# A change to a kernel

A Trainium2 kernel in raw Bass. Each change is traced through the code before it is run; then its result is given, and at the end why.

## The inputs

From the reference program:

~~~python
D_MODEL = 2048
BATCH = 1
SEQ = 256
DEPTH = 1
N_MIXERS = 3
PLE_DIM = 256
NORM_EPS = 1e-6
NEG_INF = -1e30
TINY = 1e-30
Q_BLOCK = 128
N_BUCKETS = 32
BUCKET_MAX_DIST = 2048
N_BIAS_HEADS = 16
LRU_WIDTH = D_MODEL
LRU_BLOCKS = 8
LRU_BLOCK_W = LRU_WIDTH // LRU_BLOCKS
CONV_W = 4
LRU_C = 8.0
DIL_PATTERNS = ((128, 1), (512, 4), (2048, 16))
N_DIL = len(DIL_PATTERNS)
DIL_HEADS = 16
DIL_HEAD_DIM = 64
DIL_WIDTH = DIL_HEADS * DIL_HEAD_DIM
DIL_IN_COLS = N_DIL * 3 * DIL_WIDTH + DIL_WIDTH
NSA_HEADS = 16
NSA_KV_GROUPS = 4
NSA_REP = NSA_HEADS // NSA_KV_GROUPS
NSA_HEAD_DIM = 128
NSA_WIDTH = NSA_HEADS * NSA_HEAD_DIM
NSA_KV_WIDTH = NSA_KV_GROUPS * NSA_HEAD_DIM
CMP_BLOCK = 32
CMP_STRIDE = 16
CMP_HIDDEN = 512
SEL_BLOCK = 64
SEL_TOPK = 16
WIN = 512
SEL_QCHUNK = 16
FORCE_BONUS = 1e4
NSA_SPLITS = (NSA_WIDTH,) + (NSA_KV_WIDTH,) * 6 + (3 * NSA_HEADS, NSA_WIDTH)
NSA_IN_COLS = sum(NSA_SPLITS)
N_BRANCHES = 3
POOL_WINDOWS = (2, 4, 8, 16)
N_POOL_GROUPS = 4
def setup_inputs(seed=0):
    out = dict(first_inputs(seed))
    for name, value in second_inputs(seed + 1).items():
        if name != "x":
            out[name + "_2"] = value
    return out
def setup_inputs(seed=0):
    import zlib
    import numpy as np
    out = dict(_drawn_inputs(seed))
    spreads = {}
    factors = {'a_b_r': 32.078, 'a_b_i': 8.0, 'pool_scale_2': 3.157, 'rel_bias_2': 2.752}
    for name, (base, spread) in spreads.items():
        noise = np.random.default_rng([zlib.crc32(name.encode()), seed]).standard_normal(out[name].shape)
        drawn = base * np.exp(spread * noise) if base else spread * noise
        out[name] = jnp.asarray(drawn.astype(out[name].dtype))
    for name, factor in factors.items():
        out[name] = (out[name] * factor).astype(out[name].dtype)
    return out
~~~

## The kernel

This version passes the check below. Parts that the changes do not touch are left out, as marked.

~~~python
from contextlib import ExitStack
import numpy as np
import concourse.bass as bass
from concourse import mybir
F32 = mybir.dt.float32
F32R = mybir.dt.float32r
BF16 = mybir.dt.bfloat16
ALU = mybir.AluOpType
ACT = mybir.ActivationFunctionType
AX_X = mybir.AxisListType.X
P = 128
T = 256
D = 2048
KT = D // P
EPS = 1e-6
CONV_W = 4
LRU_C = 8.0
PLE = 256
POOL_WINDOWS = (2, 4, 8, 16)
# ... lines 20 to 22 left out
HEADS = 8
HD = 128
KV_HEADS = 2
GROUP = HEADS // KV_HEADS
IDX_HEADS = 16
IDX_DIM = 64
# ... lines 29 to 38 left out
WCOLS = 1024
CHUNK = 512
N_STAGE = 4
N_SPLIT = 4
AHEAD = N_SPLIT - 1
C_POOL, C_UCONV, C_CGATE, C_BGATE, C_Q, C_KV, C_QI, C_KI, C_WI = (
    0, 1024, 2048, 3072, 4096, 5120, 5632, 6656, 6720)
TAIL = IDX_DIM + IDX_HEADS
# ... lines 47 to 50 left out
VEC_COLS = 0
# ... lines 52 to 56 left out
CST_COLS = 3 * P + 4 * PAD_POOL + 1
def shape_constants():
    cst = np.zeros((P, CST_COLS), np.float32)
    cst[:, 0:P] = np.eye(P)
    cst[:, P:2 * P] = np.eye(P)[::-1]
    cst[0:IDX_DIM, 2 * P:3 * P] = np.tile(np.eye(IDX_DIM), 2)
# ... lines 63 to 75 left out
class Queue:
    def __init__(self, done):
        self.items = []
        self.done = done
        self.count = 0
    def put(self, make, after=(), signal=True):
        if signal:
            self.count += 1
        self.items.append((make, [t for t in after if t is not None], (self.done, 1) if signal else None))
        return (self.done, self.count) if signal else None
    def put_dma(self, make, sem, after=()):
        sem[1] += 16
        self.items.append((make, [t for t in after if t is not None], (sem[0], 16)))
        return (sem[0], sem[1])
    def play(self, engine):
        seen = {}
        for make, after, inc in self.items:
            for sem, value in after:
                if seen.get(sem.name, 0) < value:
                    engine.wait_ge(sem, value)
                    seen[sem.name] = value
            if make is None:
                continue
            ins = make(engine)
            if inc:
                ins.then_inc(inc[0], inc[1])
class Tile:
    def __init__(self, loads, cols, products, needs):
        self.loads = loads
        self.cols = cols
        self.products = products
        self.needs = needs
def build(nc, x_in, p_in, vec_in, cst_in, ahead_in, onehot_in, table_in, rev_dram,
          ple_proj, ple_gate, a_in, a_r, a_i, a_out, w_in, w_tail, pool_w, w_branch, w_gate, w_out, w_up, w_down,
          out):
    with ExitStack() as ctx:
        def sem(name):
            return ctx.enter_context(nc.semaphore(name))
        cursor = [(nc.sbuf_base + 63) // 64 * 64]
# ... lines 115 to 124 left out
        stage = fixed("stage", [P, N_STAGE, WCOLS])
        w_hi = fixed("w_hi", [P, N_SPLIT, WCOLS], F32R)
        w_lo = fixed("w_lo", [P, N_SPLIT, WCOLS], F32R)
        vec = fixed("vec", [P, VEC_COLS])
        cst = fixed("cst", [P, CST_COLS])
        ones = fixed("ones", [P, P])
        ident_b = fixed("ident_b", [P, P], BF16)
        tmp = [fixed(f"tmp{i}", [P, 2 * T]) for i in range(4)]
# ... lines 133 to 141 left out
        dummy = fixed("dummy", [P, 1])
# ... lines 143 to 146 left out
        def pair(name, kts, offset, offset_lo=None):
            lo_at = offset + kts * T * 4 if offset_lo is None else offset_lo
            return at(name + "_hi", [P, kts, T], F32R, offset), at(name + "_lo", [P, kts, T], F32R, lo_at)
        u1_hi, u1_lo = pair("u1", KT, region_a)
# ... lines 151 to 160 left out
        xb = at("xb", [P, 4, T + CONV_W - 1], F32, o)
# ... lines 162 to 164 left out
        xc = at("xc", [P, 4, T], F32, o + 2048)
# ... lines 166 to 171 left out
        bias = at("bias", [P, HEADS, T], F32, region_c)
# ... lines 173 to 189 left out
        gates = at("gates", [P, 4, T], F32, o + 14336)
# ... lines 191 to 193 left out
        conv_y = at("conv_y", [P, 4, T], F32, y_base + 4096)
        conv_u = at("conv_u", [P, 4, T], F32, y_base + 8192)
        d_hi = at("d_hi", [P, 4, T], F32R, y_base + 12288)
        acc = [[ctx.enter_context(nc.psum_tensor(f"acc{s}{b}", [P, 2, T], F32)) for b in range(2)] for s in range(2)]
        misc = [ctx.enter_context(nc.psum_tensor(f"misc{i}", [P, 2 * T], F32)) for i in range(4)]
        sp_q = Queue(None)
        scalar = Queue(sem("scalar_done"))
# ... lines 201 to 207 stand in the diff
        bias_in = [sem("bias_in"), 0]
        out_done = [sem("out_done"), 0]
        def act(out, in_, func, after=(), bias=None, scale=None, accum=None):
            kw = {}
            if bias is not None:
                kw["bias"] = bias
            if scale is not None:
                kw["scale"] = scale
            if accum is not None:
                kw["accum_out"] = accum
            return scalar.put(lambda e: e.activation(out, in_, func, **kw), after)
        def tt(out, a, b, op, after=()):
            return vector.put(lambda e: e.tensor_tensor(out, a, b, op), after)
        def ts(out, a, s1, s2, op0, op1, after=()):
            if s2 is None:
                return vector.put(lambda e: e.tensor_scalar(out, a, s1, None, op0), after)
            return vector.put(lambda e: e.tensor_scalar(out, a, s1, s2, op0, op1), after)
        def stt(out, a, s, b, op0, op1, after=()):
            return vector.put(lambda e: e.scalar_tensor_tensor(out=out, in0=a, scalar=s, in1=b, op0=op0, op1=op1), after)
        def vec_do(make, after=()):
            return vector.put(make, after)
        def mm(out, lhs, rhs, start, stop, after=(), signal=False):
            return tensor.put(lambda e: e.matmul(out, lhs, rhs, start=start, stop=stop, skip_group_check=True),
                              after, signal)
        def v_of(name, i):
            return vec[:, VEC[name][0] + i:VEC[name][0] + i + 1]
        def c_of(name):
            return cst[:, CST[name][0]:CST[name][0] + CST[name][1]]
        def as32(ap):
            return ap.bitcast(F32)
        def split(hi, lo, src, after=()):
            t_hi = act(hi, src, ACT.Copy, after)
            return tt(lo, src, as32(hi), ALU.subtract, [t_hi])
        tiles = []
# ... lines 242 to 247 stand in the diff
                fn()
            else:
                job(now[0] + delay, fn)
        def job(step, fn):
            jobs.setdefault(step, []).append(fn)
# ... lines 253 to 279 stand in the diff
        def chunk_tiles(s, w, c0, act_hi, act_lo, ready, kts, k0=0):
            got_tiles = []
            per = WCOLS // CHUNK
            for i in range(0, kts, per):
# ... lines 284 to 298 stand in the diff
                        [t for dk in range(per) for t in ready(k0 + i + dk)]
                got_tiles.append(Tile([((0, WCOLS), per, src)], WCOLS, products, needs))
            return got_tiles
        def chunk(w, c0, act_hi, act_lo, ready, epilogue, kts, k0=0):
            s = chunk_no[0] % 2
            chunk_no[0] += 1
            tiles.extend(chunk_tiles(s, w, c0, act_hi, act_lo, ready, kts, k0))
            job(len(tiles) - 1, lambda: epilogue(s))
        def chunk_pair(first, second, between=None):
            sets = (chunk_no[0] % 2, (chunk_no[0] + 1) % 2)
            chunk_no[0] += 2
            a, b = (chunk_tiles(s, *q_[:5], q_[6]) for s, q_ in zip(sets, (first, second)))
            for n, tile in enumerate(t_ for pair_ in zip(a, b) for t_ in pair_):
                if between and n == between[0]:
                    between[1]()
                tiles.append(tile)
            job(len(tiles) - 2, lambda: first[5](sets[0]))
            job(len(tiles) - 1, lambda: second[5](sets[1]))
        def block_tile(w, n0, banks, act_hi, act_lo, needs, epilogue):
            src = w[n0:n0 + 2].rearrange("b (k p) d -> p (b k) d", p=P)
            def products(hi, lo):
                got = []
                for b in range(2):
                    for e in range(2):
                        for kk in range(2):
                            kt = 2 * b + kk
                            c = kt * 256 + e * P
                            o_ = banks[b][:, e, :]
                            wh, wl = hi[:, c:c + P], lo[:, c:c + P]
                            got += [(o_, wh, act_hi[:, kt, :], kk == 0 and e == 0, False),
                                    (o_, wh, act_lo[:, kt, :], False, False),
                                    (o_, wl, act_hi[:, kt, :], False, kk == 1)]
                return got
            tiles.append(Tile([((0, WCOLS), 4, src)], WCOLS, products, needs))
            job(len(tiles) - 1, epilogue)
        def evacuated(s, tokens):
            bank_free[s] = list(tokens)
        norm = {}
        misc_free = [None] * 4
        tmp_free = [[] for _ in range(4)]
        def flat(ap):
            return ap.rearrange("p k t -> p (k t)")
        def both(rstd):
            return rstd[:, :].unsqueeze(1).broadcast_to([P, 2, T])
        def square_sums(bank, parts, after, first=True, last=True):
            todo = [(part, t_) for part in parts for t_ in range(TOK_TILES)]
            for i, (part, t_) in enumerate(todo):
                t = mm(misc[bank][:, T + t_:T + t_ + 1], part[:, t_ * P:(t_ + 1) * P], ones[:, 0:1],
                       first and i == 0, last and i >= len(todo) - TOK_TILES, list(after) + [misc_free[bank]],
                       signal=i == len(todo) - 1)
            return t
        def rms(bank, after):
            t = act(rstd_col[:, :], misc[bank][:, T:T + TOK_TILES], ACT.Sqrt, after, bias=c_of("eps"), scale=1.0 / D)
            t = vec_do(lambda e: e.reciprocal(rstd_col[:, :], rstd_col[:, :]), [t])
            t = tt(rstd_diag[:, :, :], c_of("ident").unsqueeze(1).broadcast_to([P, TOK_TILES, P]),
                   rstd_col[:, :].unsqueeze(2).broadcast_to([P, TOK_TILES, P]), ALU.mult, [t])
            return mm(misc[bank][:, 0:T], ones[:, :], flat(rstd_diag[:, :, :]), True, True, [t], signal=True)
        def rms_u(after, readers):
            t = act(rstd_u[:, :], misc[0][:, 0:T], ACT.Copy, [rms(0, after)] + readers)
# ... lines 358 to 364 stand in the diff
                t = stt(lo[:, kt + d, :], x[:, kt + d, :], v_of(gain, kt + d), as32(hi[:, kt + d, :]), ALU.mult,
                        ALU.subtract, [got[d]])
# ... lines 367 to 381 stand in the diff
                t = tt(z_, z2_, e_, ALU.mult, [t])
                tt(z2_, z_, z_, ALU.mult, [t])
                state["series"] = vec_do(lambda e: e.memset(s_, 1.0 / 17), [])
            def term(odd):
                t = tt(s_, s_, z2_, ALU.mult, [state["series"]])
                state["series"] = ts(s_, s_, 1.0 / odd, None, ALU.add, None, [t])
            def result():
                t = tt(s_, s_, z_, ALU.mult, [state["series"]])
                t = ts(e_, lam, -1.0, 0.0, ALU.mult, ALU.max, [t])
                t = stt(z_, s_, 2.0, e_, ALU.mult, ALU.add, [t])
                t = ts(decay, z_, LRU_C, None, ALU.mult, None, [t])
                state["decay"] = ts(neg_decay, z_, -LRU_C, None, ALU.mult, None, [t])
            job(step, argument)
            odds = range(15, 0, -2)
            for n, odd in enumerate(odds):
                job(step + 1 + n, lambda odd=odd: term(odd))
            job(step + 1 + len(odds), result)
        decay, neg_decay = sp[:, 2, :], sp[:, 3, :]
        u1_ready = {}
        state = {}
        sq = {"t": None}
# ... lines 403 to 409 stand in the diff
            if j == 0:
                sq["t"] = vec_do(lambda e: e.tensor_copy(squares[:, :], b[:, :]), [t])
            else:
                sq["t"] = tt(squares[:, :], squares[:, :], b[:, :], ALU.add, [t, sq["t"]])
# ... lines 414 to 420 stand in the diff
            job(j + 3, lambda j=j: first_squares(j))
        job(12, first_rms)
        softplus(16)
        xc_ready, h_ready, xb_free = {}, {}, {}
        def xb_epilogue(c):
            def go(s):
                got = [tt(xb[:, 2 * b:2 * b + 2, CONV_W - 1:], acc[s][b][:, :, :], both(rstd_u), ALU.mult,
                          [tile_done[-1], state["rstd0"], t_xb_pad] + xb_free.get(c - 1, [])) for b in range(2)]
                evacuated(s, got)
                state["xb", c] = got
                if c == 0:
# ... lines 432 to 457 stand in the diff
                           [tile_done[-1]] + h_ready.get(c - 1, []), bias=v_of(name, 4 * c + j)) for j in range(4)]
                misc_free[n] = misc_free[n + 1] = got[3]
                state[key] = got[3]
                if key == "i":
                    state["xc_read"] = tile_done[-1]
                    plan_scan(c)
            banks = [misc[n + b][:, :].rearrange("p (k t) -> p k t", k=2) for b in range(2)]
            block_tile(w, 2 * c, banks, xc_hi, xc_lo, lambda: [xc_ready[c], misc_free[n], misc_free[n + 1]], go)
        def plan_scan(c):
            def decays():
                for j in range(4):
                    act(a_buf[:, j, :], r_buf[:, j, :], ACT.Exp, [state["r"], state["decay"]],
                        scale=neg_decay[:, 4 * c + j:4 * c + j + 1])
            def tanhs():
                for j in range(4):
                    state["a"] = act(t_buf[:, j, :], r_buf[:, j, :], ACT.Tanh, [state["xc_read"]],
                                     scale=decay[:, 4 * c + j:4 * c + j + 1])
# ... lines 475 to 497 left out
        def gate_epilogue(c):
            def go(s):
                ys = [y[:, 4 * c + 2 * b:4 * c + 2 * b + 2, :] for b in range(2)]
                got = [tt(ys[b], acc[s][b][:, :, :], both(rstd_u), ALU.mult, [tile_done[-1], state["rstd0"]])
                       for b in range(2)]
# ... lines 503 to 528 left out
        def add_squares(src, after, first):
            t = act(tmp[2][:, :], src, ACT.Square, list(after) + tmp_free[2])
            if first:
                sq["t"] = vec_do(lambda e: e.tensor_copy(squares[:, :], tmp[2][:, :]), [t, sq["t"]])
            else:
                sq["t"] = tt(squares[:, :], squares[:, :], tmp[2][:, :], ALU.add, [t, sq["t"]])
            tmp_free[2] = [sq["t"]]
            return t
        def all_squares():
            return [squares[:, 0:T], squares[:, T:2 * T]]
        def y_gained(s, b, c, gain, after):
            for d in range(2):
                kt = 4 * c + 2 * b + d
                t = act(y[:, kt, :], acc[s][b][:, d, :], ACT.Copy, after, scale=v_of(gain, kt))
            return t
        def y_epilogue(c, gain):
            def go(s):
                got = []
                for b in range(2):
                    y_gained(s, b, c, gain, [tile_done[-1], y_ready.get(KT // 2 - 1)])
                    got.append(add_squares(flat(acc[s][b][:, :, :]), [], c == 0 and b == 0))
                evacuated(s, got)
# ... lines 551 to 561 stand in the diff
                t_rstd = rms(1, [t_sum])
                got = [y_gained(s, b, 3, gain, []) for b in range(2)]
                state["y"] = got[1]
                evacuated(s, got)
                then(t_rstd)
            return go
        def residual_pair(j, t_rstd, after=()):
            b = tmp[j % 2]
            row = misc[1][:, 0:T].unsqueeze(1).broadcast_to([P, 2, T])
            t = tt(b[:, :].rearrange("p (k t) -> p k t", k=2), y[:, 2 * j:2 * j + 2, :], row, ALU.mult,
                   [t_rstd] + list(after) + tmp_free[j % 2])
            misc_free[1] = t
            t = tt(flat(x[:, 2 * j:2 * j + 2, :]), flat(x[:, 2 * j:2 * j + 2, :]), b[:, :], ALU.add, [t])
            tmp_free[j % 2] = [t]
# ... lines 576 to 578 left out
        def load_p():
            state["p32"] = scalar.put_dma(lambda e: e.dma_start(p32[:, :], p_in), p_in_sem, [tile_done[-1], y_ready[7]])
# ... lines 581 to 589 left out
        p_in_sem = [sem("p_in"), 0]
# ... lines 591 to 651 left out
        def bias_rev():
            t = mm(misc[1][0:HEADS, 0:REV], table[:, :], onehot[:, :], True, True, [state["late"], misc_free[1]],
                   signal=True)
# ... lines 655 to 660 left out
        def tail_chunk(epilogue):
            s = chunk_no[0] % 2
            chunk_no[0] += 1
            per = KT // 2
            for k0 in range(0, KT, per):
                src = w_tail[:, k0:k0 + per, :]
                def products(hi, lo, k0=k0):
                    got = []
                    for dk in range(per):
                        kt = k0 + dk
                        c = slice(dk * TAIL, (dk + 1) * TAIL)
                        o_ = acc[s][0][0:TAIL, 0, :]
                        xh, xl = u2_hi[:, kt, :], u2_lo[:, kt, :]
                        got += [(o_, hi[:, c], xh, kt == 0, False), (o_, hi[:, c], xl, False, False),
                                (o_, lo[:, c], xh, False, kt == KT - 1)]
                    return got
                def needs(k0=k0):
                    return (list(bank_free[s]) if k0 == 0 else []) + [t for d in range(per) for t in ready_u2(k0 + d)]
                tiles.append(Tile([((0, per * TAIL), per, src)], per * TAIL, products, needs))
            job(len(tiles) - 1, lambda: epilogue(s))
        def tail_epilogue(s):
            kiwi = tmp[3][:, 0:T]
            t = tt(kiwi[0:TAIL, :], acc[s][0][0:TAIL, 0, :], rstd_u[0:TAIL, :], ALU.mult,
                   [tile_done[-1], state["rstd2"]] + tmp_free[3])
            evacuated(s, [t])
            def spread():
                t1 = mm(misc[1][:, 0:T], cst[0:IDX_DIM, CST["twice"][0]:CST["twice"][0] + P], kiwi[0:IDX_DIM, :],
                        True, True, [t, misc_free[1]], signal=True)
                for t_ in range(TOK_TILES):
                    t2 = mm(misc[2][:, t_ * IDX_HEADS:(t_ + 1) * IDX_HEADS], kiwi[0:TAIL, t_ * P:(t_ + 1) * P],
                            cst[0:TAIL, IDX_DIM:TAIL], True, True, [t, misc_free[2]], signal=True)
                tmp_free[3] = [t2]
                state["ki"] = misc_free[1] = act(ki[:, :], misc[1][:, 0:T], ACT.Copy, [t1])
                state["wi"] = misc_free[2] = act(wi[:, :, :].rearrange("p t h -> p (t h)"),
                                                 misc[2][:, 0:TOK_TILES * IDX_HEADS], ACT.Copy, [t2],
                                                 scale=IDX_HEADS ** -0.5)
            soon(1, spread)
        def copy_epilogue(dst, j0, key, scale=1.0):
# ... lines 699 to 704 left out
        def kv_chunk():
            s = chunk_no[0] % 2
            chunk_no[0] += 1
            for i in range(0, KT, 2):
                src = w_in[i * P:(i + 2) * P, C_KV:C_KV + CHUNK].rearrange("(k p) n -> p k n", p=P)
                def products(hi, lo, i=i):
                    got = []
                    for dk in range(2):
                        kt = i + dk
                        xh, xl = u2_hi[:, kt, :], u2_lo[:, kt, :]
                        for j in range(KV_HEADS):
                            c = dk * CHUNK + j * HD
                            o_ = acc[s][0][:, j, :]
                            wh, wl = hi[:, c:c + HD], lo[:, c:c + HD]
                            got += [(o_, wh, xh, kt == 0 and j == 0, False), (o_, wh, xl, False, False),
                                    (o_, wl, xh, False, kt == KT - 1)]
                        for t_ in range(TOK_TILES):
                            c = dk * CHUNK + KV_HEADS * HD
                            o_ = acc[s][1][:, t_, :]
                            tok = slice(t_ * P, (t_ + 1) * P)
                            wh, wl = hi[:, c:c + KV_HEADS * HD], lo[:, c:c + KV_HEADS * HD]
                            got += [(o_, xh[:, tok], wh, kt == 0 and t_ == 0, False), (o_, xl[:, tok], wh, False, False),
                                    (o_, xh[:, tok], wl, False, kt == KT - 1)]
                    return got
                tiles.append(Tile([((0, WCOLS), 2, src)], WCOLS, products,
                                  lambda i=i: (list(bank_free[s]) if i == 0 else []) + ready_u2(i)))
            def epilogue(s=s):
                t1 = tt(k[:, :, :], acc[s][0][:, :, :], both(rstd_u), ALU.mult, [tile_done[-1]])
                for t_ in range(TOK_TILES):
                    t2 = act(v[:, t_, :], acc[s][1][:, t_, :], ACT.Copy, [tile_done[-1], state["rstd2"]],
                             scale=rstd_col[:, t_:t_ + 1])
                evacuated(s, [t1, t2])
                state["k"], state["v"] = t1, t2
            job(len(tiles) - 1, epilogue)
# ... lines 739 to 742 left out
        def score_dots(n, t_, heads, nk):
            for i, h in enumerate(heads):
                bank = score_banks(n)[h % 2]
                lo_p = (h % 2) * IDX_DIM
                tok = mm(misc[bank][:, i // 2 * nk:(i // 2 + 1) * nk],
                         qi[lo_p:lo_p + IDX_DIM, h // 2, t_ * P:(t_ + 1) * P],
                         ki[lo_p:lo_p + IDX_DIM, 0:nk], True, True, [state["qi"], state["ki"], misc_free[bank]],
                         signal=i == len(heads) - 1)
# ... lines 751 to 766 left out
        def topk_round(t_, r, nk):
            src = score[:, t_, 0:nk] if r == 0 else left[:, 0:nk]
# ... lines 769 to 774 left out
        def a_logits(n, t_, heads, nk):
            for i, h in enumerate(heads):
                o_ = misc[1][:, i * nk:(i + 1) * nk]
# ... lines 778 to 781 left out
                tok = mm(o_, ident_b[:, :], mask[:, t_, 0:nk], False, True, [state["mask"], state["identb"]],
                         signal=i == len(heads) - 1)
# ... lines 784 to 805 left out
        def a_turn(n, t_, heads, nk):
            for b in range(4):
                dst, src = misc[2][:, b * P:(b + 1) * P], prob[n % 2][:, b * P:(b + 1) * P]
                tok = tensor.put(lambda e, dst=dst, src=src: e.transpose(dst, src, c_of("ident")),
                                 [unit[n], misc_free[2]], b == 3)
# ... lines 811 to 817 left out
        def a_values(n, t_, heads, nk):
            kb = nk // P
            for i, h in enumerate(heads):
                g = h // GROUP
                for b in range(kb):
                    tok = mm(misc[3][:, i * P:(i + 1) * P], v[:, b, g * HD:(g + 1) * HD],
                             prob_t[n % 2][:, i * kb + b, :], b == 0, b == kb - 1, [unit[n], state["v"], misc_free[3]],
                             signal=i == len(heads) - 1 and b == kb - 1)
            unit["prob_t_free", n % 2] = tok
            unit[n] = tok
        def a_out_split(n, t_, heads, nk):
            g, h0 = len(heads), heads[0]
            src = misc[3][:, 0:g * P].rearrange("p (g q) -> p g q", g=g)
            hi, lo = (b_[:, h0:h0 + g, t_ * P:(t_ + 1) * P] for b_ in (o_hi, o_lo))
# ... lines 832 to 834 left out
        def plan_attention(step):
            n = 0
            for t_, per, nk in ((0, 4, P), (1, 2, T)):
                for h in range(0, IDX_HEADS, per):
                    hh = list(range(h, h + per))
                    for d, fn in enumerate((score_dots, score_relu, score_add)):
# ... lines 841 to 849 left out
                    step += 1
                job(step - 1, lambda t_=t_, nk=nk: topk_mask(t_, nk))
            units = [(0, list(range(h, h + 4)), P) for h in range(0, HEADS, 4)] + \
                    [(1, list(range(h, h + 2)), T) for h in range(0, HEADS, 2)]
            stages = (a_logits, a_max, a_exp, a_norm, a_turn, a_turned, a_values, a_out_split)
            return units, stages, step
# ... lines 856 to 862 stand in the diff
        tail_chunk(tail_epilogue)
        score_step = len(tiles) + 1
        for c in range(2):
            chunk(w_in, C_Q + c * CHUNK, u2_hi, u2_lo, ready_u2, copy_epilogue(q, 4 * c, "q", HD ** -0.5), KT)
        kv_chunk()
        kv_end = len(tiles) - 1
        units, stages, attn_step = plan_attention(score_step)
        attn_step = max(attn_step, kv_end) + 1
        order = [units[2], units[3], units[0], units[4], units[5], units[1]]
        n_units = len(order)
        GAP = 3
        for n, (t_, hh, nk) in enumerate(order):
            for d, fn in enumerate(stages):
# ... lines 876 to 899 left out
        def window_sums(c, g, t):
            w_ = POOL_WINDOWS[2 * c + g]
            window["src"], window["t"], window["n"] = pool_u[:, 2 * g:2 * g + 2, :], t, 0
            def double(have):
                n, src, t = window["n"], window["src"], window["t"]
                dst = tmp[n % 2][:, :].rearrange("p (k t) -> p k t", k=2)
# ... lines 906 to 1014 left out
        mix = {}
        def gate_chunk(n, c):
            def go(s):
# ... lines 1018 to 1020 left out
                def sigmoids():
                    for j in range(4):
                        t = act(gates[:, j, :], gates[:, j, :], ACT.Sigmoid, [got[j // 2]],
                                bias=v_of("b_gate", n * KT + 4 * c + j))
# ... lines 1025 to 1027 left out
        def up_chunk(n, c, hi, lo, k0, ready):
            def go(s):
                got = []
                for b in range(2):
                    j = 4 * c + 2 * b
                    g = flat(gates[:, 2 * b:2 * b + 2, :])
                    ys = flat(y[:, j:j + 2, :])
                    if n == 0:
                        got.append(tt(ys, flat(acc[s][b][:, :, :]), g, ALU.mult,
                                      [tile_done[-1], mix["gates"], mix["y_free"]]))
# ... lines 1038 to 1040 left out
                                  [tile_done[-1], mix["gates"]] + tmp_free[b]))
# ... lines 1042 to 1065 left out
        attn_needed = len(tiles) - 4 * 4 - 3 * 8
        assert attn_step + GAP * n_units + 8 < attn_needed
        def ready_mix(kt):
            return [mix["mixed", kt // 2]]
        for c in range(3):
            chunk(w_out, c * CHUNK, mix_hi, mix_lo, ready_mix, y_epilogue(c, "gain1"), KT)
            if c == 1:
                job(len(tiles) - 1, load_sqrt)
        u3_ready = {}
        def after_out(t_rstd):
# ... lines 1076 to 1085 stand in the diff
        chunk(w_out, 3 * CHUNK, mix_hi, mix_lo, ready_mix, y_last("gain1", after_out), KT)
        hid_ready = {}
        def up_epilogue(c):
            n0 = 2 * (c % 2)
            buf = tmp[n0:n0 + 2]
            def go(s):
                got = []
                for b in range(2):
                    got.append(stt(buf[b][:, :].rearrange("p (k t) -> p k t", k=2), acc[s][b][:, :, :], 0.0,
                                   both(rstd_u), ALU.max, ALU.mult, [tile_done[-1], state["rstd3"]] + tmp_free[n0 + b]))
                evacuated(s, got)
                low_of = {}
                def hidden():
                    for b in range(2):
                        j = 4 * c + 2 * b
                        t = act(buf[b][:, :], buf[b][:, :], ACT.Square, [got[b]])
                        low_of[b] = act(flat(hid_hi[:, j:j + 2, :]), buf[b][:, :], ACT.Copy, [t])
                def lows():
                    for b in range(2):
                        j = 4 * c + 2 * b
                        t = tt(flat(hid_lo[:, j:j + 2, :]), buf[b][:, :], as32(flat(hid_hi[:, j:j + 2, :])),
                               ALU.subtract, [low_of[b]])
                        tmp_free[n0 + b] = [t]
                        hid_ready[j // 2] = t
                soon(1, hidden)
                soon(2, lows)
            return go
        def down_epilogue(half, c):
            def go(s):
                if half == 0:
                    got = [act(flat(y[:, 4 * c + 2 * b:4 * c + 2 * b + 2, :]), flat(acc[s][b][:, :, :]), ACT.Copy,
                               [tile_done[-1]] + [misc_free[1]]) for b in range(2)]
# ... lines 1118 to 1128 stand in the diff
                            soon(2, lambda: y_gain3(c, b, [t]))
                        soon(b + 1, squares_and_gain)
                evacuated(s, got)
                if c == 3:
                    finish(got)
            return go
        def y_gain3(c, b, after):
            for d in range(2):
                kt = 4 * c + 2 * b + d
                state["y_gained", 2 * c + b] = act(y[:, kt, :], y[:, kt, :], ACT.Copy, after, scale=v_of("gain3", kt))
        def finish(got):
            t_sum = square_sums(1, all_squares(), [sq["t"]], True, False)
            squared = []
            for b in range(2):
                n = 2 + b
                t = act(tmp[n][:, :], flat(y[:, 12 + 2 * b:14 + 2 * b, :]), ACT.Square, [got[b]] + tmp_free[n])
                t_sum = square_sums(1, [tmp[n][:, 0:T], tmp[n][:, T:2 * T]], [t], False, b == 1)
# ... lines 1146 to 1153 left out
            sp_q.items.append((None, [(out_done[0], out_done[1])], None))
        hidden_kt = MLP // 2 // P
        for half in range(2):
            ups = [(w_up, half * (MLP // 2) + c * CHUNK, u3_hi, u3_lo, lambda kt: [u3_ready[kt // 2]],
                    up_epilogue(c), KT) for c in range(MLP // 2 // CHUNK)]
            if half == 0:
                chunk_pair(*ups[:2])
            for c in range(2 if half == 0 else 0, len(ups)):
                chunk(*ups[c])
            rows = w_down[half * (MLP // 2):(half + 1) * (MLP // 2), :]
            for c in range(4):
                chunk(rows, c * CHUNK, hid_hi, hid_lo, lambda kt: [hid_ready[kt // 2]],
                      down_epilogue(half, c), hidden_kt)
                if (half, c) == (1, 1):
                    job(len(tiles), load_sqrt)
        for n in range(0, N_STAGE, 2):
# ... lines 1170 to 1175 stand in the diff
            if n % 2 == 0:
                first_gain(n // 2)
            split_tile(n)
        step = 0
        while step < len(tiles) or any(s_ >= step for s_ in jobs):
            if step + AHEAD < len(tiles):
                split_tile(step + AHEAD)
            if step < len(tiles):
# ... lines 1184 to 1190 left out
        def _(e):
            sp_q.play(e)
# ... lines 1193 to 1201 left out
def kernel(**inputs):
# ... lines 1203 to 1206 left out
    get = {k_: _np.asarray(v_) for k_, v_ in inputs.items()}
# ... lines 1208 to 1222 left out
    cst, ahead, onehot = shape_constants()
# ... lines 1224 to 1244 left out
    got = _run(nc, [arrays], core_ids=[0]).results[0]["out_dram"]
    return _np.ascontiguousarray(got.transpose(2, 1, 0)).reshape(1, T, D)
~~~

## The check

Each version is built for the chip and then run in the instruction-level simulator with its race detector on. The run must end, and the outputs must be finite and agree with the reference within bounds. A version can fail by a data race, a semaphore race, a deadlock, NaN or inf, wrong values, a read of memory that it has not written, or a refusal by the build. The simulator fills memory that was never written with NaN and refuses most reads of bytes that still belong to an earlier tile. The race detector takes semaphore waits and drains, with what follows from them, as order. Queue order serves between TensorE's matmuls and transposes, except in the row-tile case below; on another engine it does not order a compute instruction's write after an earlier compute instruction's read, whatever the distance. It also counts as data races, when nothing orders them, two engines on one PSUM bank and 32-partition quadrant, reads included; two matmuls from different row tiles of one tiling mode into one bank and quadrant; and two Pool instructions in which different Q7 cores both read or both write the same 16 partitions, the cores being counted from each operand's start partition. A wait on an engine's compute instruction covers its earlier compute instructions. Most reads of SBUF or PSUM bytes last written under another tensor's name are refused, padding included.

## Change 1, to the kernel above

~~~diff
--- before.py
+++ after.py
@@ -201,7 +201,8 @@
         vector = Queue(sem("vector_done"))
         tensor = Queue(sem("tensor_done"))
         stage_in = [[sem(f"stage_in{i}"), 0] for i in range(N_STAGE)]
-        const_in = [sem("const_in"), 0]
+        vec_loaded = [sem("vec_loaded"), 0]
+        cst_loaded = [sem("cst_loaded"), 0]
         x_in_sem = [[sem(f"x_in{i}"), 0] for i in range(KT // 2)]
         late_in = [sem("late_in"), 0]
         rev_out = [sem("rev_out"), 0]
@@ -242,6 +243,8 @@
         jobs = {}
         tile_done = []
         split_done = {}
+        first_half_split = {}
+        half_done = [None]
         now = [0]
         def soon(delay, fn):
             if delay == 0:
@@ -253,27 +256,44 @@
         def load_tile(n):
             slot = n % N_STAGE
             before = [split_done[n - N_STAGE]] if n >= N_STAGE else []
-            for (a, b), shape_k, src in tiles[n].loads:
+            loads = tiles[n].loads
+            if n == 0:
+                (a, b), k_, src = loads[0]
+                loads = [((h * b // 2, (h + 1) * b // 2), k_ // 2, src[:, h * k_ // 2:(h + 1) * k_ // 2, :])
+                         for h in range(2)]
+            for (a, b), shape_k, src in loads:
                 dst = stage[:, slot, a:b].rearrange("p (k n) -> p k n", k=shape_k)
                 sp_q.put_dma(lambda e, dst=dst, src=src: e.dma_start(dst, src), stage_in[slot], before)
             tiles[n].landed = (stage_in[slot][0], stage_in[slot][1])
         def split_tile(n):
             slot, buf, cols = n % N_STAGE, n % N_SPLIT, tiles[n].cols
             free = [tile_done[n - N_SPLIT]] if n >= N_SPLIT else []
-            src = stage[:, slot, 0:cols]
-            hi = w_hi[:, buf, 0:cols]
-            t_hi = act(hi, src, ACT.Copy, [tiles[n].landed] + free)
-            split_done[n] = tt(w_lo[:, buf, 0:cols], src, as32(hi), ALU.subtract, [t_hi])
+            halves = [(0, cols // 2), (cols // 2, cols)] if n == 0 else [(0, cols)]
+            for i, (a, b) in enumerate(halves):
+                landed = (tiles[n].landed[0], tiles[n].landed[1] - 16 * (len(halves) - 1 - i))
+                src = stage[:, slot, a:b]
+                hi = w_hi[:, buf, a:b]
+                t_hi = act(hi, src, ACT.Copy, [landed] + free)
+                split_done[n] = tt(w_lo[:, buf, a:b], src, as32(hi), ALU.subtract, [t_hi])
+                if i == 0:
+                    first_half_split[n] = split_done[n]
             if n + N_STAGE < len(tiles):
                 load_tile(n + N_STAGE)
         def multiply_tile(n):
             buf = n % N_SPLIT
             tile = tiles[n]
-            after = [split_done[n]] + tile.needs()
             products = tile.products(w_hi[:, buf, :], w_lo[:, buf, :])
+            half = len(products) // 2
             for i, (out_, lhs, rhs, start, stop) in enumerate(products):
-                token = mm(out_, lhs, rhs, start, stop, after, signal=i == len(products) - 1)
-                after = ()
+                after = []
+                if i == 0:
+                    after = [first_half_split[n]] + tile.needs()
+                elif i == half:
+                    after = [split_done[n]]
+                if i == half - 1:
+                    half_done[0] = mm(out_, lhs, rhs, start, stop, after, signal=True)
+                else:
+                    token = mm(out_, lhs, rhs, start, stop, after, signal=i == len(products) - 1)
             tile_done.append(token)
         bank_free = [[], []]
         chunk_no = [0]
@@ -284,15 +304,17 @@
                 src = w[i * P:(i + per) * P, c0:c0 + CHUNK].rearrange("(k p) n -> p k n", p=P)
                 def products(hi, lo, i=i):
                     got = []
-                    for dk in range(per):
+                    order = [(dk, j) for dk in range(per) for j in range(CHUNK // P)]
+                    if i + per == kts:
+                        order.sort(key=lambda o: o[1])
+                    for dk, j in order:
                         kt = i + dk
-                        for j in range(CHUNK // P):
-                            c = dk * CHUNK + j * P
-                            o_ = acc[s][j // 2][:, j % 2, :]
-                            wh, wl = hi[:, c:c + P], lo[:, c:c + P]
-                            xh, xl = act_hi[:, k0 + kt, :], act_lo[:, k0 + kt, :]
-                            got += [(o_, wh, xh, kt == 0 and j % 2 == 0, False), (o_, wh, xl, False, False),
-                                    (o_, wl, xh, False, kt == kts - 1)]
+                        c = dk * CHUNK + j * P
+                        o_ = acc[s][j // 2][:, j % 2, :]
+                        wh, wl = hi[:, c:c + P], lo[:, c:c + P]
+                        xh, xl = act_hi[:, k0 + kt, :], act_lo[:, k0 + kt, :]
+                        got += [(o_, wh, xh, kt == 0 and j % 2 == 0, False), (o_, wh, xl, False, False),
+                                (o_, wl, xh, False, kt == kts - 1)]
                     return got
                 def needs(i=i):
                     return (list(bank_free[s]) if i == 0 else []) + \
@@ -358,7 +380,7 @@
             misc_free[0] = t
             return t
         def load_sqrt():
-            act(dummy[:, :], c_of("eps"), ACT.Sqrt, [t_const])
+            act(dummy[:, :], c_of("eps"), ACT.Sqrt, [(cst_loaded[0], 16)])
         def gained_split(kt, gain, hi, lo, after):
             got = [act(hi[:, kt + d, :], x[:, kt + d, :], ACT.Copy, after, scale=v_of(gain, kt + d)) for d in range(2)]
             for d in range(2):
@@ -367,15 +389,15 @@
             return t
         def load_x(j):
             sp_q.put_dma(lambda e: e.dma_start(x[:, 2 * j:2 * j + 2, :], x_in[:, 2 * j:2 * j + 2, :]), x_in_sem[j])
-        for d_, s_ in [(vec[:, :], vec_in), (cst[:, :], cst_in)]:
-            t_const = scalar.put_dma(lambda e, d_=d_, s_=s_: e.dma_start(d_, s_), const_in)
+        t_vec = scalar.put_dma(lambda e: e.dma_start(vec[:, :], vec_in), vec_loaded)
         t_ones = vec_do(lambda e: e.memset(ones[:, :], 1.0))
+        act(dummy[:, :], ones[:, 0:1], ACT.Copy, [t_ones])
         t_xb_pad = vec_do(lambda e: e.memset(xb[:, :, 0:CONV_W - 1], 0.0))
         def softplus(step):
             lam = vec[:, VEC["lam"][0]:VEC["lam"][0] + KT]
             e_, z_, z2_, s_ = (sp[:, i, :] for i in range(4))
             def argument():
-                t = act(e_, lam, ACT.Abs, [t_const])
+                t = act(e_, lam, ACT.Abs, [t_vec])
                 t = act(e_, e_, ACT.Exp, [t], scale=-1.0)
                 t = ts(z_, e_, 2.0, None, ALU.add, None, [t])
                 t = vec_do(lambda e: e.reciprocal(z2_, z_), [t])
@@ -403,7 +425,7 @@
         def ready_u(kt):
             return [u1_ready[kt // 2]]
         def first_gain(j):
-            u1_ready[j] = gained_split(2 * j, "norm_pre", u1_hi, u1_lo, [(x_in_sem[j][0], 16), t_const])
+            u1_ready[j] = gained_split(2 * j, "norm_pre", u1_hi, u1_lo, [(x_in_sem[j][0], 16), t_vec])
         def first_squares(j):
             b = tmp[j % 4]
             t = act(b[:, :], flat(x[:, 2 * j:2 * j + 2, :]), ACT.Square, [(x_in_sem[j][0], 16)] + tmp_free[j % 4])
@@ -414,7 +436,7 @@
             tmp_free[j % 4] = [sq["t"]]
         def first_rms():
             t = square_sums(0, all_squares(), [sq["t"], t_ones])
-            state["rstd0"] = rms_u([t], [])
+            state["rstd0"] = rms_u([t, (cst_loaded[0], 16)], [])
         for j in range((AHEAD + 1) // 2, KT // 2):
             job(2 * j - AHEAD, lambda j=j: first_gain(j))
         for j in range(KT // 2):
@@ -432,26 +454,26 @@
                     plan_conv(0, 1)
             return go
         def plan_conv(c, delay):
-            for j in range(4):
-                soon(delay + j, lambda j=j: conv(c, (j,)))
+            for n in range(4):
+                js, taps = ((0, 1), (2, 3))[n // 2], ((0, 1), (2, 3))[n % 2]
+                soon(delay + n, lambda js=js, taps=taps: conv(c, js, taps))
             def conv_split():
                 xc_ready[c] = split(flat(xc_hi[:, :, :]), flat(xc_lo[:, :, :]), flat(xc[:, :, :]),
                                     xb_free[c] + [state.get("xc_read"), state.get("t_buf_free")])
             soon(delay + 4, conv_split)
-        def conv(c, js):
-            got = state["xb", c]
-            toks = {}
-            for i in range(CONV_W):
+        def conv(c, js, taps):
+            for i in taps:
                 for j in js:
                     kt = 4 * c + j
                     w_ = v_of("a_conv_w", kt * CONV_W + i)
                     if i == 0:
-                        toks[j] = ts(xc[:, j, :], xb[:, j, 0:T], w_, v_of("a_conv_b", kt), ALU.mult, ALU.add,
-                                     [got[j // 2], state.get("xc_free")])
+                        state["conv", j] = act(xc[:, j, :], xb[:, j, 0:T], ACT.Identity,
+                                               [state["xb", c][j // 2], state.get("xc_free")],
+                                               bias=v_of("a_conv_b", kt), scale=w_)
                     else:
-                        toks[j] = stt(xc[:, j, :], xb[:, j, i:i + T], w_, xc[:, j, :], ALU.mult, ALU.add,
-                                      [toks[j]])
-            xb_free[c] = [toks[js[-1]]]
+                        state["conv", j] = stt(xc[:, j, :], xb[:, j, i:i + T], w_, xc[:, j, :], ALU.mult, ALU.add,
+                                               [state["conv", j]])
+            xb_free[c] = [state["conv", js[-1]]]
         def recurrence_gate(buf, w, name, key, n, c):
             def go():
                 got = [act(buf[:, j, :], banks[j // 2][:, j % 2, :], ACT.Sigmoid,
@@ -551,11 +573,11 @@
             return go
         def y_last(gain, then):
             def go(s):
-                t_tile = tile_done[-1]
+                t_banks = [half_done[0], tile_done[-1]]
                 t_sum = square_sums(1, all_squares(), [sq["t"]], True, False)
                 for b in range(2):
                     n = 2 + b
-                    t = act(tmp[n][:, :], flat(acc[s][b][:, :, :]), ACT.Square, [t_tile] + tmp_free[n])
+                    t = act(tmp[n][:, :], flat(acc[s][b][:, :, :]), ACT.Square, [t_banks[b]] + tmp_free[n])
                     t_sum = square_sums(1, [tmp[n][:, 0:T], tmp[n][:, T:2 * T]], [t], False, b == 1)
                     tmp_free[n] = [t_sum]
                 sq["t"] = t_sum
@@ -856,7 +878,7 @@
         chunk_pair(*((w_in, C_QI + c * CHUNK, u2_hi, u2_lo, ready_u2, copy_epilogue(qi, 4 * c, "qi"), KT)
                      for c in range(2)))
         def make_identb():
-            state["identb"] = vec_do(lambda e: e.tensor_copy(ident_b[:, :], c_of("ident")), [t_const])
+            state["identb"] = vec_do(lambda e: e.tensor_copy(ident_b[:, :], c_of("ident")), [(cst_loaded[0], 16)])
         job(len(tiles) - 7, bias_table)
         job(len(tiles) - 5, make_identb)
         job(len(tiles) - 3, bias_rev)
@@ -1076,10 +1098,21 @@
             state["rstd_y3"] = t_rstd
             for j in range(KT // 2):
                 soon(3 * j // 2, lambda j=j: residual3(j))
-                soon(3 * j // 2 + 2, lambda j=j: add_squares(flat(x[:, 2 * j:2 * j + 2, :]), [u3_ready[j]], j == 0))
+                if j < KT // 4:
+                    soon(3 * j // 2 + 2,
+                         lambda j=j: add_squares(flat(x[:, 2 * j:2 * j + 2, :]), [u3_ready[j]], j == 0))
+                else:
+                    soon(3 * j // 2 + 1, lambda j=j: late_squares(j))
             soon(13, norm3)
+        def late_squares(j):
+            n = 2 + j % 2
+            if j == KT // 4:
+                square_sums(0, all_squares(), [sq["t"]], True, False)
+            t = act(tmp[n][:, :], flat(x[:, 2 * j:2 * j + 2, :]), ACT.Square, [u3_ready[j]] + tmp_free[n])
+            state["sums3"] = square_sums(0, [tmp[n][:, 0:T], tmp[n][:, T:2 * T]], [t], False, j == KT // 2 - 1)
+            tmp_free[n] = [state["sums3"]]
         def norm3():
-            state["rstd3"] = rms_u([square_sums(0, all_squares(), [sq["t"]])], [mix["gates"]])
+            state["rstd3"] = rms_u([state["sums3"]], [mix["gates"]])
         def residual3(j):
             t = residual_pair(j, state["rstd_y3"], [state["y"]] if j >= 6 else [])
             u3_ready[j] = gained_split(2 * j, "gain2", u3_hi, u3_lo, [t])
@@ -1118,11 +1151,12 @@
                     evacuated(s, got)
                     mix["half0", c] = got[1]
                     return
+                t_banks = [half_done[0], tile_done[-1]]
                 got = []
                 for b in range(2):
                     j = 4 * c + 2 * b
                     ys = flat(y[:, j:j + 2, :])
-                    got.append(tt(ys, flat(acc[s][b][:, :, :]), ys, ALU.add, [tile_done[-1], mix["half0", c]]))
+                    got.append(tt(ys, flat(acc[s][b][:, :, :]), ys, ALU.add, [t_banks[b], mix["half0", c]]))
                     if c < 3:
                         def squares_and_gain(b=b, ys=ys):
                             t = add_squares(ys, [got[b]], c == 0 and b == 0)
@@ -1170,6 +1204,7 @@
             load_x(n // 2)
             load_tile(n)
             load_tile(n + 1)
+        sp_q.put_dma(lambda e: e.dma_start(cst[:, :], cst_in), cst_loaded)
         for j in range(N_STAGE // 2, KT // 2):
             load_x(j)
         for n in range(AHEAD):
~~~

### Trace

1. The diff, hunk by hunk.
- `const_in` becomes `vec_loaded` and `cst_loaded`.
- `first_half_split` and `half_done` are added.
- `load_tile(0)` issues two DMAs into stage slot 0. `split_tile(0)` works in two halves. `multiply_tile` waits in two places and signals once more, at its middle.
- `chunk_tiles` orders its last tile by output column j (banks acc[s][0], acc[s][1]).
- `load_sqrt`, `softplus`, `first_gain`, `first_rms` and `make_identb` wait on the new tokens. `dummy` gets an early Copy.
- The conv's first tap moves to ScalarE, in two-column, two-tap steps on `xc` and `xb`.
- `y_last` and `down_epilogue` read bank 0 after `half_done[0]`.
- `late_squares` sums j = 4..7 through tmp[2], tmp[3] and misc[0].
- The `cst` load moves to `sp_q`.

2. Constants. `vec` is loaded by the scalar queue, `cst` by `sp_q` after tiles 0..3, each with its own semaphore reaching 16. The earliest printed reader of `cst` is `first_rms` at step 12. `rms_u([t, (cst_loaded[0], 16)], [])` hands the wait to the Sqrt activation that reads `eps`. The VectorE read of `ident` comes after a reciprocal that waits on that activation. `load_sqrt` and `make_identb` wait directly. `vec` is waited on by ScalarE in `first_gain` through `t_vec`, and VectorE follows via `got[d]`. The `cst` DMA has no wait, so `sp_q` cannot block there. This closes.

3. `act(dummy[:, :], ones[:, 0:1], ACT.Copy, [t_ones])` reads a [128, 1] column that the memset wrote, behind a wait. Nothing printed reads `dummy`. The later writes of `dummy` in `load_sqrt` come after ScalarE waits on `tile_done`, whose matmuls followed this Copy through `split_done`, so this closes.

4. Tile 0 loads. A chunk tile has `((0, WCOLS), per, src)` with per = 2, so the halves are columns 0:512 and 512:1024 with k = 1 and src slices 0:1 and 1:2. Shapes agree. Both go through `sp_q.put_dma(..., stage_in[slot], before)` with slot 0 and `before = []`. The counter goes 0, 16, 32, and `landed` is (stage_in0, 32).

5. Tile 0 split. For i = 0, `landed = (tiles[n].landed[0], tiles[n].landed[1] - 16 * (len(halves) - 1 - i))` is 32 - 16 = 16; for i = 1 it is 32. Does a value of 16 mean that the first half has landed? Between the two DMAs on `sp_q` there is no wait: both have empty `after`, and they are neighbours in the queue. The Trainium skill (DMA: Bandwidth & Descriptors) says that completion is not FIFO per issuing engine, and that with two DMAs in flight on one semaphore a wait for the first one's count can be filled by the second's early engine completions. So value 16 can be made of increments of either DMA. ScalarE then reads `stage[:, 0, 0:512]` with no order against the first DMA's write. The second wait, for 32, needs everything and is sound. No wait comes between the DMAs on any schedule, so the ambiguity is in the program itself. This is a fault: a wait that different increments can meet.

6. Does any other stage wait share this shape? For n = 4 in slot 0, `load_tile(4)` waits on `split_done[0]`, the second half's subtraction, which follows the wait for 32. The next value is 48 and is the only one outstanding. Other tiles printed have one load each. Only tile 0 is exposed.

7. `multiply_tile`. A chunk tile has 8 (dk, j) pairs and 24 products; half = 12. For tile 0, products 0..11 are dk = 0, columns 0:512, guarded by `first_half_split[0]`; product 12 waits on `split_done[0]`. For n ≥ 1 the two tokens are equal. Block, tail and kv tiles also have 24 products, so i == half - 1 never coincides with the last one. This closes.

8. Last tile order. Sorting by j gives (0,0),(1,0),(0,1),(1,1) first: 12 products, all in acc[s][0]. The other 12 are in acc[s][1]. For each j, dk = 0 precedes dk = 1, and start flags belong to kt = 0, in another tile for KT = 16. Each acc tensor is 2 x 256 x 4 = 2048 bytes, one bank, so reading bank 0 after `half_done[0]` while the PE writes bank 1 touches different banks. `y_last` and `down_epilogue` take the token immediately in `go`, beside `tile_done[-1]`. The later `y_gained` reads of bank 1 follow ScalarE's wait for `t_banks[1]`. This closes.

9. Conv. Tap 0 is `activation(..., ACT.Identity)` with [128, 1] scale and bias, legal by the ScalarE page. It waits on `state["xb", c][j // 2]`, and those VectorE writes waited on the pad memset. Each later tap waits on `state["conv", j]`. Trips: n = 0 does j 0,1 taps 0,1; n = 1 does j 0,1 taps 2,3; n = 2 and 3 do j 2,3. The final `xb_free[c]` is j = 3, tap 3, on VectorE; it covers the earlier VectorE taps, which waited on ScalarE's reads of `xb`. `conv_split` at delay + 4 comes after. The assignment of `xc_free` is in left-out lines, so its cover of the readers of `xc` for c ≥ 1 cannot be read here.

10. `late_squares`. `add_squares` for j = 0..3 runs at offsets 2, 3, 5, 6; `late_squares` for j = 4..7 at 7, 8, 10, 11; `residual3` for those at 6, 7, 9, 10; `norm3` at 13. So `sq["t"]` is j = 3's and `u3_ready[j]` exists. In misc[0], start is set once, at j = 4, and stop at j = 7; no printed matmul with start goes into misc[0] between. tmp[2] serves j = 4, 6 and tmp[3] j = 5, 7, each behind `tmp_free[n]`. Could `up_epilogue(1)` hold these buffers then? The pair's 16 tiles put its epilogues at offsets 15 and 16, past 11. The next write of `squares`, in `down_epilogue`, follows a `tile_done` wait that covers the TensorE read. This closes.

11. Weighing. Step 5 is met first, at the first weight tile, and does not depend on timing: the wait for 16 on stage_in0 has two unordered DMAs that can fill it. The unordered read of the stage bytes is its consequence, so the semaphore race ranks above the data race. The unseen `xc_free` lines are a lesser, unproven risk. What remains in doubt is whether the detector treats two DMAs of one queue as ordered, which the Trainium skill denies. The forecast is a semaphore race.

Verdict before the run: it fails with a semaphore race (chance of passing: 18 in 100).

### Result

The version failed with a semaphore race.

~~~text
SemaphoreRace: Activation (I-1525) waits for semaphore $103 stage_in0 >= 16, which can be met by SP (I-133) (incremented it to 16) and also by SP (I-134) (incremented it to 32): on hardware the wait may pass after either.
~~~

## Trying a fix

Step 5 found this fault. The message's wait, `stage_in0 >= 16` on Activation (I-1525), is the first-half wait in `split_tile(0)`; SP (I-133) and SP (I-134) are the two half loads that raise the count to 16 and 32 with no wait between them.

~~~diff
--- before.py
+++ after.py
@@ -202,4 +202,5 @@
         tensor = Queue(sem("tensor_done"))
         stage_in = [[sem(f"stage_in{i}"), 0] for i in range(N_STAGE)]
+        first_half_in = [sem("first_half_in"), 0]
         vec_loaded = [sem("vec_loaded"), 0]
         cst_loaded = [sem("cst_loaded"), 0]
@@ -264,5 +265,6 @@
             for (a, b), shape_k, src in loads:
                 dst = stage[:, slot, a:b].rearrange("p (k n) -> p k n", k=shape_k)
-                sp_q.put_dma(lambda e, dst=dst, src=src: e.dma_start(dst, src), stage_in[slot], before)
+                into = first_half_in if n == 0 and a == 0 else stage_in[slot]
+                sp_q.put_dma(lambda e, dst=dst, src=src: e.dma_start(dst, src), into, before)
             tiles[n].landed = (stage_in[slot][0], stage_in[slot][1])
         def split_tile(n):
@@ -271,5 +273,5 @@
             halves = [(0, cols // 2), (cols // 2, cols)] if n == 0 else [(0, cols)]
             for i, (a, b) in enumerate(halves):
-                landed = (tiles[n].landed[0], tiles[n].landed[1] - 16 * (len(halves) - 1 - i))
+                landed = (first_half_in[0], first_half_in[1]) if n == 0 and i == 0 else tiles[n].landed
                 src = stage[:, slot, a:b]
                 hi = w_hi[:, buf, a:b]
~~~

Each half of tile 0 now has its own semaphore, and each reaches 16 by one DMA only. The load of tile 4 raises `stage_in0` to 32 after `split_done[0]`, so after both waits. One semaphore is added. The left-out `xc_free` lines and the rest of the change, which the first message may have hidden, remain as risks; the printed orders of banks, `squares` and `tmp` hold, so a pass is likely. Chance of passing: 84 in 100.

The patched version passed the check.

The run confirms that a separate count for each half closes the race; the patched version was not run on a chip. The patch cures the fault: it adds one semaphore and no wait, keeps both half loads in flight together and keeps the early split, so no part of the change is given up. The pass also covers the rest of the change as a whole, though no run tested those hunks alone. The printed lines show no other place to mend.

## Why change 1 failed

The deciding rule is in the Trainium skill's DMA page: two DMAs in flight that share a semaphore can fill each other's counts, and completion is not FIFO per issuing engine. Only the full total is sound.

Before the change each printed tile had one load, and `const_in`, which carried two DMAs, was waited on at its total.

A chip could be harmed too: that page reports stale data read under such sharing, and the bytes at risk here are `stage` columns 0 to 511 (not run).

The trace in hindsight. Step 5 decided it, and step 6 rightly limits the fault to tile 0. The result settles the doubt of step 11 for these two loads on one queue: the checker does not treat their increments of `stage_in0` as ordered. Step 9 left the `xc_free` assignment open because its lines are left out. The patched version leaves the conv code as change 1 made it, and the check accepts it, so the check found no fault there; the lines themselves remain unseen.

To carry over. When one DMA is split into two on a shared semaphore, check every wait below the combined total: unless the second DMA is held until the first has landed, only the total proves anything, and an early wait for one half needs its own semaphore.
